# A change to a kernel

A Trainium2 kernel in Tile for eight cores. Each change is traced through the code before it is run; then its result is given, and at the end why.

## The inputs

From the reference program:

~~~python
D_MODEL = 2048
BATCH = 1
SEQ = 256
DEPTH = 2
GRID_W = 64
CTX_LEN = 256
EXPAND = 2
D_INNER = EXPAND * D_MODEL
A_WIDTH = D_INNER // 2
H_A = 8
DV_A = A_WIDTH // H_A
DK_A = DV_A // 2
QK_WIDTH = H_A * DK_A
B_WIDTH = D_INNER - A_WIDTH
G_B = 8
GB_DIM = B_WIDTH // G_B
EVEN_IN = 2 * QK_WIDTH + 2 * A_WIDTH + 2 * B_WIDTH
C_WIDTH = D_INNER
ODD_IN = 4 * C_WIDTH
CONV_W = 3
CHUNK = 128
ROPE_BASE = 10000.0
EPS = 1e-6
N_EVEN = (DEPTH + 1) // 2
N_ODD = DEPTH // 2
kernel_name = "hybrid_retnet_fnet_shortconv_prefix_dit"
_drawn_inputs = setup_float32
def setup_float32(seed: int = 0) -> dict:
    key = jax.random.key(0)
    ks = jax.random.split(key, 15)
    def nrm(k, shape, scale):
        return jax.random.normal(k, shape, jnp.float32) * scale
    base = jnp.asarray(np.log(-np.log1p(-2.0 ** (-5.0 - np.arange(H_A)))), jnp.float32)
    return {
        'x': nrm(ks[0], (BATCH, SEQ, D_MODEL), 1.0),
        'c': nrm(ks[1], (BATCH, D_MODEL), 1.0),
        'ctx': nrm(ks[2], (BATCH, CTX_LEN, D_MODEL), 1.0),
        'c_ctx': nrm(ks[3], (D_MODEL,), 1.0),
        'ada_w': nrm(ks[4], (DEPTH, D_MODEL, 3 * D_MODEL), 0.5 * D_MODEL ** -0.5),
        'ada_b': nrm(ks[5], (DEPTH, 3 * D_MODEL), 0.02),
        'norm_w': 1.0 + nrm(ks[6], (DEPTH, D_MODEL), 0.02),
        'ev_w_in': nrm(ks[7], (N_EVEN, D_MODEL, EVEN_IN), D_MODEL ** -0.5),
        'ret_decay_logit': base[None, None, :] + nrm(ks[8], (N_EVEN, 2, H_A), 0.1),
        'fno_w': nrm(ks[9], (N_EVEN, G_B, GB_DIM, GB_DIM), GB_DIM ** -0.5),
        'ev_w_out': nrm(ks[10], (N_EVEN, D_INNER, D_MODEL), D_INNER ** -0.5),
        'od_w_in': nrm(ks[11], (N_ODD, D_MODEL, ODD_IN), D_MODEL ** -0.5),
        'conv_w': nrm(ks[12], (N_ODD, CONV_W, C_WIDTH), CONV_W ** -0.5),
        'od_w_out': nrm(ks[13], (N_ODD, C_WIDTH, D_MODEL), C_WIDTH ** -0.5),
        'final_norm_w': 1.0 + nrm(ks[14], (D_MODEL,), 0.02),
    }
def setup_float32(seed=0):
    import zlib
    import numpy as np
    out = dict(_drawn_inputs(seed))
    spreads = {}
    factors = {'norm_w': 4.967, 'final_norm_w': 2.785}
    for name, (base, spread) in spreads.items():
        noise = np.random.default_rng([zlib.crc32(name.encode()), seed]).standard_normal(out[name].shape)
        drawn = base * np.exp(spread * noise) if base else spread * noise
        out[name] = __import__('jax').numpy.asarray(drawn.astype(out[name].dtype))
    for name, factor in factors.items():
        out[name] = (out[name] * factor).astype(out[name].dtype)
    return out
def setup_inputs():
    return {k: jnp.asarray(v).astype(jnp.bfloat16) for k, v in setup_float32(0).items()}
~~~

## The kernel

This version passes the check below. Lines that stand in the diff are not repeated here, as marked.

~~~python
import numpy as np
import ml_dtypes
import concourse.bass as bass
import concourse.tile as tile
from concourse import mybir
from concourse.kernels.custom_comms.mesh import (
    tile_mesh_allgather_device,
    tile_mesh_alltoall_device,
)
BF = mybir.dt.bfloat16
F32 = mybir.dt.float32
I32 = mybir.dt.int32
ACTF = mybir.ActivationFunctionType
ALU = mybir.AluOpType
AX = ("core_a", "core_b", "hbm")
GROUPS = [list(range(8))]
EPS = 1e-6
D = 2048
NC = 16
SYNC = mybir.DependencyInfo(mybir.DependencyClass.Sync, mybir.DependencyReason.DATA)
def input_shard_spec():
    return {
        "norm_w": (None, AX),
        "ret_decay_logit": (None, None, AX),
        "fno_w": (None, AX, None, None),
        "conv_w": (None, None, AX),
        "od_w_out": (None, AX, None),
    }
def _consts():
    p = np.arange(128)
    cols = {}
    out = []
    pos = 0
    def add(name, a):
        nonlocal pos
        a = np.asarray(a, np.float32).reshape(128, -1)
        cols[name] = (pos, pos + a.shape[1])
        pos += a.shape[1]
        out.append(a)
    add("perm", np.eye(128)[(p + 64) % 128])
    t = np.arange(256)
    inv = 10000.0 ** (-np.arange(32) / 32.0)
    ang = np.concatenate([(t // 64)[:, None] * inv, (t % 64)[:, None] * inv], -1).T
    add("cos", np.concatenate([np.cos(ang), np.cos(ang)], 0))
    add("sin", np.concatenate([-np.sin(ang), np.sin(ang)], 0))
# ... lines 46 to 68 stand in the diff
    def PS(shape=(128, 512), dt=F32):
        return pp.tile(list(shape), dt, name="ps", tag="ps")
    def mm(o, lhsT, rhs, start, stop):
        nc.tensor.matmul(o, lhsT, rhs, start=start, stop=stop)
    chain = []
    def wl(dst, src, depth=4):
        ins_ = nc.sync.dma_start(out=dst, in_=src)
        if len(chain) >= depth:
            tc.add_manual_dep(ins_.ins, chain[-depth].ins.name, SYNC, reason="bounded queue")
        chain.append(ins_)
    def load_cols(dst, w, c0, n, pieces=4):
        s = w[:, bass.ds(pid * n + c0, n)].rearrange("(k p) n -> p k n", p=128)
# ... lines 81 to 115 stand in the diff
    adaw = {}
# ... lines 117 to 145 stand in the diff
        out=identf[:], in_=identf[:], pattern=[[-1, 128]], compare_op=ALU.is_equal, fill=0.0, base=0,
        channel_multiplier=1,
    )
    identb = T([128, 128], BF, "identb")
    nc.vector.tensor_copy(identb[:], identf[:])
    ident = identb[:]
    lnk = T([128, 1], F32, "lnk")
    nc.vector.memset(lnk[:], float(-0.5 * np.log(128.0)))
    rel = T([128, 2, 256], F32, "rel", tag="t2a")
    nc.gpsimd.iota(
        rel[:], [[-128, 2], [1, 256]], base=0, channel_multiplier=-1, allow_small_or_imprecise_dtypes=True
    )
    tio = T([128, 256], F32, "tio", tag="t1a")
    nc.gpsimd.iota(tio[:], [[1, 256]], base=1, channel_multiplier=0, allow_small_or_imprecise_dtypes=True)
    jio = T([128, 2], F32, "jio")
    nc.gpsimd.iota(jio[:], [[128, 2]], base=0, channel_multiplier=1, allow_small_or_imprecise_dtypes=True)
    pst = PS((128, 48), BF)
    nc.tensor.transpose(pst[:, :], stage[:, :], ident[0:48, 0:48])
    scT = T([128, NC, 2], BF, "scT")
    vecs = T([128, 16], F32, "vecs")
    chalf = T([128, 32], F32, "chalf")
    cth = T([128, 32], F32, "cth")
    nc.scalar.activation(cth[:], pst[:, 0:32], ACTF.Tanh, scale=0.5)
    nc.vector.tensor_scalar(chalf[:], pst[:, 0:32], 0.5, None, ALU.mult)
    nc.vector.tensor_copy(vecs[:], pst[:, 32:48])
    nc.vector.scalar_tensor_tensor(
        scT[:].rearrange("p k s -> p s k"), cth[:].rearrange("p (s k) -> p s k", s=2), 1.0,
# ... lines 173 to 214 stand in the diff
    nc.vector.tensor_scalar(tio2[:], tio[:], -1.0, 257.0, ALU.mult, ALU.add)
# ... lines 216 to 226 stand in the diff
            o = ps0[:, (2 * s + j) * 2 : (2 * s + j) * 2 + 2]
# ... lines 228 to 303 stand in the diff
            pr[name] = PS()
            mm(pr[name][:, 0:256], C("perm"), raw[name][:], True, True)
        for name in ("k", "q"):
            t1 = T([128, 256], F32, name + "t1", tag="t1a")
            nc.vector.tensor_tensor(t1[:], raw[name][:], C("cos"), ALU.mult)
            t2 = T([128, 256], F32, name + "t2", tag="t1b")
            nc.vector.tensor_tensor(t2[:], pr[name][:, 0:256], C("sin"), ALU.mult)
            rot[name] = T([128, 256], BF, name + "r")
            nc.vector.tensor_tensor(rot[name][:], t1[:], t2[:], ALU.add)
        qs = T([128, 2, 256], BF, "qs")
        for d in range(2):
            nc.vector.tensor_tensor(qs[:, d, :], rot["q"][:], xif[:, d, :], ALU.mult)
        fcs = C("fcs").rearrange("p (k c) -> p k c", k=2)
        G = T([128, 2, 2, 256], BF, "G", tag="t2a")
        for ct in range(2):
            ps = PS()
            for half in range(2):
                for k in range(2):
                    mm(
                        ps[:, half * 256 : half * 256 + 256],
                        fcs[:, k, half * 256 + ct * 128 : half * 256 + ct * 128 + 128], fno[:, k, :], k == 0, k == 1,
                    )
            nc.scalar.mul(G[:, ct, 0, :], ps[:, 0:256], 1.0 / 256)
            nc.scalar.mul(G[:, ct, 1, :], ps[:, 256:512], -1.0 / 256)
        A = T([128, 2, 512], BF, "A", tag="t2b")
        for ct in range(2):
            ps = PS()
# ... lines 331 to 354 stand in the diff
            for ct in range(2):
                for half in range(2):
                    mm(
                        poy[tt][:, 256:512], A[:, ct, half * 256 + tt * 128 : half * 256 + tt * 128 + 128],
                        G[:, ct, half, :], n == 0, n == 3,
                    )
                    n += 1
        st = T([128, 2, 256], BF, "st")
        psS = PS()
        for d in range(2):
            for tt in range(2):
                mm(psS[:, d * 256 : d * 256 + 256], kcs[:, tt, d, :], vc[:, tt, :], tt == 0, tt == 1)
        nc.scalar.copy(st[:].rearrange("p a b -> p (a b)"), psS[:])
        def gates(tt, lo, hi, ps):
            for k in range(lo, hi):
                mm(ps[:], hx[:, k, tt * 128 : tt * 128 + 128], win[:, k, 768:1280], k == 0, k == NC - 1)
        yc, sg = {}, {}
        def gate_out(tt, ps):
            sg[tt] = T([128, 512], BF, "sg", tag="sg", bufs=2)
            nc.scalar.activation(sg[tt][:], ps[:], ACTF.Silu)
            yc[tt] = T([128, 512], BF, "yc", tag="yc", bufs=2)
            nc.vector.tensor_tensor(yc[tt][:, 256:512], poy[tt][:, 256:512], sg[tt][:, 256:512], ALU.mult)
            nc.vector.scalar_tensor_tensor(
                yc[tt][:, 0:256], poy[tt][:, 0:256], rso[:, tt : tt + 1], sg[tt][:, 0:256], ALU.mult, ALU.mult
            )
        pga = [PS(), PS()]
        gates(0, 0, 6, pga[0])
        oss = T([128, 2], F32, "oss")
        for tt in range(2):
            s = slice(tt * 128, tt * 128 + 128)
            for jt in range(2):
# ... lines 386 to 396 stand in the diff
                nc.tensor.transpose(pt[:, k * 128 : k * 128 + 128], y[:, k * 128 : k * 128 + 128], ident)
            yt = T([128, 4, 128], BF, "yt", tag=tag)
            nc.vector.tensor_copy(yt[:].rearrange("p a b -> p (a b)"), pt[:])
            return yt
        def outproj(yt, w, part, qs_):
            for q in qs_:
                ps = PS()
                for k in range(4):
                    mm(ps[:], yt[:, k, :], w(k)[:, q * 512 : q * 512 + 512], k == 0, k == 3)
                o = part[:, q * 512 : q * 512 + 512]
                if q % 2:
# ... lines 408 to 457 stand in the diff
            for key in keys:
                for j in range(2):
                    for k in range(NC):
                        mm(
                            ps[:, n : n + 1], adaw[key][:, k, j * 128 : j * 128 + 128], scT[:, k, 0:1],
                            k == 0, k == NC - 1,
# ... lines 464 to 544 stand in the diff
    for k in range(4):
        for g in range(2):
            wl(
                wo1[k // 2][:, k % 2, g * 1024 : g * 1024 + 1024],
# ... lines 549 to 565 stand in the diff
            s1[h] = T([128, 512], BF, "s1", tag=("t1a", "t1b")[h])
            nc.scalar.activation(s1[h][:], ps[:], ACTF.Silu)
            pc = PS()
            for w, m in enumerate((C("prv"), ident, C("nxt"))):
                mm(pc[:], m, zw[h][:, w, :], w == 0, w == 2)
            cs[h] = T([128, 512], F32, "cs", tag=("t2c", "t2d")[h])
            nc.vector.tensor_tensor(cs[h][:], pc[:], s1[h][:], ALU.mult)
        psa = ada_cols([(1, 2)])
        col2 = T([128, 2], F32, "col2")
        nc.vector.tensor_tensor(col2[:], psa[:, 0:2], vecs[:, 10:12], ALU.add)
# ... lines 576 to 582 stand in the diff
            nc.vector.tensor_tensor(y1[h][:], ps[:], cs[h][:], ALU.mult)
        y_mul(0, ps)
        ps = proj1(odb, 0, 1, 0, 8)
# ... lines 586 to 608 stand in the diff
~~~

## The check

Each version is built for the chip and then run in the instruction-level simulator with its race detector on. The run must end, and the outputs must be finite and agree with the reference within bounds. A version can fail by a data race, a semaphore race, a deadlock, NaN or inf, wrong values, a read of memory that it has not written, or a refusal by the build. The simulator fills memory that was never written with NaN and refuses most reads of bytes that still belong to an earlier tile. Tile gives a tile its slot at its first write; tiles of one tag take their slots in the order in which the code first writes them, while other ready work may be reordered; a deadlock over slots is found when the kernel is built. The race detector takes semaphore waits and drains, with what follows from them, as order. Queue order serves between TensorE's matmuls and transposes, except in the row-tile case below; on another engine it does not order a compute instruction's write after an earlier compute instruction's read, whatever the distance. It also counts as data races, when nothing orders them, two engines on one PSUM bank and 32-partition quadrant, reads included; two matmuls from different row tiles of one tiling mode into one bank and quadrant; and two Pool instructions in which different Q7 cores both read or both write the same 16 partitions, the cores being counted from each operand's start partition. A wait on an engine's compute instruction covers its earlier compute instructions. Most reads of SBUF or PSUM bytes last written under another tensor's name are refused, padding included.

## Change 1, to the kernel above

~~~diff
--- before.py
+++ after.py
@@ -46,23 +46,24 @@
     j = np.arange(2)[None, :] * 128 + p[:, None]
     w = 2 * np.pi * (j[:, :, None] * t[None, None, :] % 256) / 256.0
     add("fcs", np.concatenate([np.cos(w), np.sin(w)], 2))
-    add("blk", (p[:, None] % 16) == (p[None, :] % 16))
     band = np.zeros((128, 240))
     band[p, 112 + p % 16] = 1
     add("band", band)
     add("prv", (p[:, None] == p[None, :] - 1) & (p[None, :] % 64 != 0))
     add("nxt", (p[:, None] == p[None, :] + 1) & (p[None, :] % 64 != 63))
-    return np.concatenate(out, 1).astype(ml_dtypes.bfloat16), cols
+    blk = ((p[:, None] % 16) == (p[None, :] % 16)).astype(np.float32)
+    return np.concatenate(out, 1).astype(ml_dtypes.bfloat16), cols, blk
 def kernel(tc, ins, outs):
     nc = tc.nc
-    carr, ccol = _consts()
+    carr, ccol, blk = _consts()
     cdram = nc.inline_tensor(carr, name="kconst")
+    bdram = nc.inline_tensor(blk, name="kblk")
     ET = mybir.EngineType
     with tc.sbuf_pool(name="sb", bufs=1) as sb, tc.psum_pool(name="ps", bufs=8) as pp, tc.manual_schedule(
-        engines={ET.PE, ET.DVE, ET.Activation, ET.SP}
+        engines={ET.PE, ET.DVE, ET.Activation, ET.SP, ET.Pool}
     ):
-        _body(tc, nc, ins, outs[0], sb, pp, cdram, ccol)
-def _body(tc, nc, ins, out, sb, pp, cdram, ccol):
+        _body(tc, nc, ins, outs[0], sb, pp, cdram, bdram, ccol)
+def _body(tc, nc, ins, out, sb, pp, cdram, bdram, ccol):
     pid = nc.sync.partition_id()
     def T(shape, dt, name, **kw):
         return sb.tile(shape, dt, name=name, **kw)
@@ -81,35 +82,52 @@
         st = NC // pieces
         for i in range(pieces):
             wl(dst[:, i * st : (i + 1) * st, :], s[:, i * st : (i + 1) * st, :])
-    def rsqrt(y, ss, n, tmp):
-        x, b = tmp
-        nc.vector.tensor_scalar(x, ss, 1.0 / n, EPS, ALU.mult, ALU.add)
-        nc.vector.tensor_scalar(y.bitcast(I32), x.bitcast(I32), -0.5, 1597463007.0, ALU.mult, ALU.add)
-        for _ in range(2):
-            nc.vector.scalar_tensor_tensor(b, y, -0.5, y, ALU.mult, ALU.mult)
-            nc.vector.tensor_tensor(b, b, x, ALU.mult)
-            nc.vector.scalar_tensor_tensor(y, b, 1.5, y, ALU.add, ALU.mult)
-    def rms(ss, n, nm, w=1):
-        t = [T([128, w], F32, nm + str(i)) for i in range(3)]
-        rsqrt(t[0][:], ss, n, (t[1][:], t[2][:]))
-        return t[0]
+    def rms(ss, nm, w=1):
+        t = T([128, w], F32, nm)
+        u = T([128, w], F32, nm + "e")
+        nc.vector.tensor_scalar(u[:], ss, EPS, None, ALU.add)
+        nc.gpsimd.tensor_tensor(t[:], u[:], mhalf[:, 0:w], ALU.pow)
+        return t
+    mhalf = T([128, 2], F32, "mhalf")
+    nc.vector.memset(mhalf[:], -0.5)
+    holder = {}
+    def gather(sem, dst, src, pattern, sizes=None):
+        cc = holder["cc"]
+        inc = cc.remote_dma_broadcast_einops(dst, src, remote_sem=cc.sems[sem], repeat=pattern, sizes=sizes)
+        cc.wait_inc(cc.sems[sem], inc, acquire=[dst])
+    def a2a(sem, dst, src, pattern="R (S i) f -> S (R i) f"):
+        cc = holder["cc"]
+        inc = cc.remote_dma_broadcast_einops(dst, src, remote_sem=cc.sems[sem], rearrange=pattern)
+        cc.wait_inc(cc.sems[sem], inc, acquire=[dst])
     mod0 = T([128, 8, 8], F32, "mod0")
-    mod1 = T([128, 768], F32, "mod1")
+    mod1 = T([128, 8, 4], F32, "mod1")
+    g0r = T([128, 256], F32, "g0r")
+    call = T([128, 8, NC, 32], BF, "call", tag="b")
     rx0 = [T([128, D], BF, f"rx0{h}", tag=f"rx{h}") for h in range(2)]
     h1all = [T([128, 8, NC, 16], BF, f"h1all{h}") for h in range(2)]
+    block1 = tc.collective(
+        replica_groups=GROUPS, sems=8,
+        shared_outs=[
+            mod0[:], call[:], g0r[:], mod1[:], rx0[0][:], rx0[1][:], h1all[0][:], h1all[1][:]
+        ],
+    )
+    holder["cc"] = block1.__enter__()
     cst = T([128, ccol["nxt"][1]], BF, "cst")
     def C(name):
         a, b = ccol[name]
         return cst[:, a:b]
     stage = T([48, 128], BF, "stage")
     xin = T([128, 2, D], BF, "xin", tag="a")
-    cin = T([128, 2, D], BF, "cin", tag="b")
+    xown = T([128, 2, 256], BF, "xown")
+    cown = T([128, 2, 256], BF, "cown")
+    blkf = T([128, 128], F32, "blkf")
     lgraw = T([128, 2], BF, "lgraw")
     nc.scalar.dma_start(out=xin[:, 0, :], in_=ins["x"][0, 0:128, :])
     nc.scalar.dma_start(out=stage[0:16, :], in_=ins["c"][0, :].rearrange("(k p) -> k p", p=128))
     nc.scalar.dma_start(out=stage[16:32, :], in_=ins["c_ctx"][:].rearrange("(k p) -> k p", p=128))
     nc.scalar.dma_start(out=stage[44:48, :], in_=ins["norm_w"][:, :].rearrange("l (j p) -> (l j) p", p=128))
     nc.scalar.dma_start(out=xin[:, 1, :], in_=ins["x"][0, 128:256, :])
+    nc.scalar.dma_start(out=blkf[:], in_=bdram[:, :])
     nc.scalar.dma_start(out=lgraw[:], in_=ins["ret_decay_logit"][0, :, 0].partition_broadcast(128))
     adab = ins["ada_b"][:, :].rearrange("l (s n) -> (l s) n", s=3)[:, bass.ds(pid * 256, 256)]
     nc.sync.dma_start(out=stage[32:44, :], in_=adab.rearrange("a (j p) -> a j p", p=128))
@@ -117,29 +135,43 @@
     def load_ada(l, s):
         adaw[l, s] = T([128, NC, 256], BF, f"ada{l}{s}", tag="ada", bufs=3)
         load_cols(adaw[l, s][:], ins["ada_w"][l], s * D, 256)
+    xd = nc.dram_tensor("xown_rows", [2, 128, 256], BF)
+    cd = nc.dram_tensor("cown_rows", [2, 128, 256], BF)
     load_ada(0, 1)
+    for h in range(2):
+        nc.sync.dma_start(
+            out=cd[h, :, :].rearrange("(q i) f -> q i f", q=8),
+            in_=ins["ctx"][0, bass.ds(pid * 32 + 16 * h, 16), :].rearrange("i (q f) -> q i f", q=8),
+        )
     load_ada(0, 0)
+    nc.sync.dma_start(out=cown[:], in_=cd[:, :, :].rearrange("h p f -> p h f"))
     win = T([128, NC, 1280], BF, "win", tag="win")
     wi = ins["ev_w_in"][0]
+    load_cols(win[:, :, 128:384], wi, 2048, 256)
+    load_cols(win[:, :, 384:640], wi, 6144, 256)
     load_cols(win[:, :, 0:128], wi, 1024, 128, 2)
     load_cols(win[:, :, 640:768], wi, 0, 128, 2)
-    load_cols(win[:, :, 128:384], wi, 2048, 256)
-    for h in range(2):
-        for g in range(2):
-            wl(cin[:, h, g * 1024 : g * 1024 + 1024], ins["ctx"][0, 128 * h : 128 * h + 128, g * 1024 : g * 1024 + 1024])
-    load_cols(win[:, :, 384:640], wi, 6144, 256)
     wl(cst[:], cdram[:, :])
     fno = T([128, 2, 256], BF, "fno")
     wl(fno[:], ins["fno_w"][0, 0].rearrange("(k p) n -> p k n", p=128))
-    xd = nc.dram_tensor("xown_rows", [2, 128, 256], BF)
-    for h in range(2):
-        wl(
-            xd[h, :, :].rearrange("(q i) f -> q i f", q=8),
-            ins["x"][0, bass.ds(pid * 16 + 128 * h, 16), :].rearrange("i (q f) -> q i f", q=8),
-        )
     load_cols(win[:, :, 768:1024], wi, 4096, 256)
     load_cols(win[:, :, 1024:1280], wi, 8192, 256)
+    for h in range(2):
+        nc.sync.dma_start(
+            out=xd[h, :, :].rearrange("(q i) f -> q i f", q=8),
+            in_=ins["x"][0, bass.ds(pid * 16 + 128 * h, 16), :].rearrange("i (q f) -> q i f", q=8),
+        )
     load_ada(0, 2)
+    nc.sync.dma_start(out=xown[:], in_=xd[:, :, :].rearrange("h p f -> p h f"))
+    wo0 = T([128, 4, D], BF, "wo0", tag="wo")
+    for k in range(4):
+        for g in range(2):
+            wl(
+                wo0[:, k, g * 1024 : g * 1024 + 1024],
+                ins["ev_w_out"][0][
+                    bass.ds(pid * 256 + (k // 2) * 2048 + (k % 2) * 128, 128), g * 1024 : g * 1024 + 1024
+                ],
+            )
     identf = T([128, 128], F32, "identf")
     nc.gpsimd.memset(identf[:], 1.0)
     nc.gpsimd.affine_select(
@@ -173,42 +205,32 @@
         chalf[:].rearrange("p (s k) -> p s k", s=2), ALU.add, ALU.mult,
     )
     xnT = T([128, NC, 256], BF, "xnT", tag="c")
-    cnT = T([128, NC, 256], BF, "cnT", tag="d")
     junk = T([128, D], BF, "junk", tag="junk")
     junk2 = T([128, D], BF, "junk2", tag="junk2")
     xss = T([128, 2], F32, "xss")
     css = T([128, 2], F32, "css")
-    def sumsq_act(src, h, ss):
-        nc.scalar.activation(junk[:], src[:, h, :], ACTF.Square, accum_out=ss[:, h : h + 1])
-    def sumsq_dve(src, h, ss):
-        nc.vector.scalar_tensor_tensor(
-            junk2[:], src[:, h, :], 1.0, src[:, h, :], ALU.mult, ALU.mult, accum_out=ss[:, h : h + 1]
-        )
-    def norm_scale(src, h, ss, nm):
-        rs = rms(ss[:, h : h + 1], D, nm + f"rs{h}")
-        nc.vector.tensor_scalar(src[:, h, :], src[:, h, :], rs[:], None, ALU.mult)
-    def norm_T(src, dst, h):
+    RD = float(D) ** -0.5
+    def norm_T(h):
         for g in range(2):
             pt = PS((128, 1024), BF)
             for c in range(8):
                 nc.tensor.transpose(
-                    pt[:, 128 * c : 128 * c + 128], src[:, h, (8 * g + c) * 128 : (8 * g + c + 1) * 128], ident
+                    pt[:, 128 * c : 128 * c + 128], xin[:, h, (8 * g + c) * 128 : (8 * g + c + 1) * 128], ident
                 )
-            o = dst[:, 8 * g : 8 * g + 8, 128 * h : 128 * h + 128]
+            o = xnT[:, 8 * g : 8 * g + 8, 128 * h : 128 * h + 128]
             i = pt[:].rearrange("p (c t) -> p c t", c=8)
             if g:
                 nc.scalar.copy(o, i)
             else:
                 nc.vector.tensor_copy(o, i)
-    sumsq_act(xin, 0, xss)
-    norm_scale(xin, 0, xss, "x")
-    norm_T(xin, xnT, 0)
-    sumsq_dve(xin, 1, xss)
-    norm_scale(xin, 1, xss, "x")
+    xrs = {}
+    for h in range(2):
+        nc.scalar.activation(junk[:], xin[:, h, :], ACTF.Square, scale=RD, accum_out=xss[:, h : h + 1])
+        xrs[h] = rms(xss[:, h : h + 1], f"xrs{h}")
+    nc.vector.tensor_scalar(xin[:, 0, :], xin[:, 0, :], xrs[0][:], None, ALU.mult)
+    norm_T(0)
     lg = T([128, 2], F32, "lg")
     nc.scalar.activation(lg[:], lgraw[:], ACTF.Exp)
-    nc.vector.tensor_scalar_mul(lg[:], lg[:], -1.0)
-    zfb = T([128, 2, 2], F32, "zfb")
     jio2 = T([128, 2], F32, "jio2")
     nc.vector.tensor_scalar(jio2[:], jio[:], -1.0, 255.0, ALU.mult, ALU.add)
     tio2 = T([128, 256], F32, "tio2", tag="t1b")
@@ -216,11 +238,24 @@
     relf = rel[:].rearrange("p a b -> p (a b)")
     rneg = T([128, 512], F32, "rneg", tag="t2b")
     nc.vector.tensor_scalar(rneg[:], relf, -1.0, 0.0, ALU.mult, ALU.max)
+    nc.vector.tensor_scalar_mul(lg[:], lg[:], -1.0)
+    nc.vector.tensor_scalar(xin[:, 1, :], xin[:, 1, :], xrs[1][:], None, ALU.mult)
+    zfb = T([128, 2, 2], F32, "zfb")
     nc.scalar.activation(zfb[:, 0, :], jio2[:], ACTF.Exp, scale=lg[:, 0:1], bias=lnk[:])
     nc.scalar.activation(zfb[:, 1, :], jio[:], ACTF.Exp, scale=lg[:, 1:2], bias=lnk[:])
     xif = T([128, 2, 256], F32, "xif", tag="t2d")
     nc.scalar.activation(xif[:, 0, :], tio[:], ACTF.Exp, scale=lg[:, 0:1])
     nc.scalar.activation(xif[:, 1, :], tio2[:], ACTF.Exp, scale=lg[:, 1:2])
+    nc.vector.tensor_scalar(relf, relf, 0.0, lg[:, 0:1], ALU.max, ALU.mult)
+    nc.vector.scalar_tensor_tensor(relf, rneg[:], lg[:, 1:2], relf, ALU.mult, ALU.add)
+    dmat = T([128, 512], F32, "dmat", tag="t2c")
+    nc.scalar.activation(dmat[:], relf, ACTF.Exp, bias=lnk[:])
+    warm = T([128, 1], F32, "warm")
+    nc.scalar.activation(warm[:], lnk[:], ACTF.Silu)
+    for h in range(2):
+        nc.vector.scalar_tensor_tensor(
+            junk2[:, 0:256], cown[:, h, :], 1.0 / D, cown[:, h, :], ALU.mult, ALU.mult, accum_out=css[:, h : h + 1]
+        )
     ps0 = PS((128, 8))
     for s in (1, 0):
         for j in range(2):
@@ -228,76 +263,83 @@
             for k in range(NC):
                 mm(o, adaw[0, s][:, k, j * 128 : j * 128 + 128], scT[:, k, :], k == 0, k == NC - 1)
     pack0 = T([128, 2, 4], F32, "pack0")
-    for j in range(2):
-        nc.vector.tensor_scalar(
-            pack0[:, j, 0:2], ps0[:, (2 + j) * 2 : (2 + j) * 2 + 2], vecs[:, 2 + j : 3 + j], 1.0, ALU.add, ALU.add
-        )
-        nc.vector.tensor_scalar(pack0[:, j, 2:4], ps0[:, j * 2 : j * 2 + 2], vecs[:, j : j + 1], None, ALU.add)
-    for j in range(2):
-        nc.vector.tensor_scalar(pack0[:, j, 0:2], pack0[:, j, 0:2], vecs[:, 12 + j : 13 + j], None, ALU.mult)
-    holder = {}
-    def gather(sem, dst, src, pattern, sizes=None):
-        cc = holder["cc"]
-        inc = cc.remote_dma_broadcast_einops(dst, src, remote_sem=cc.sems[sem], repeat=pattern, sizes=sizes)
-        cc.wait_inc(cc.sems[sem], inc, acquire=[dst])
-    def a2a(sem, dst, src, pattern="R (S i) f -> S (R i) f"):
-        cc = holder["cc"]
-        inc = cc.remote_dma_broadcast_einops(dst, src, remote_sem=cc.sems[sem], rearrange=pattern)
-        cc.wait_inc(cc.sems[sem], inc, acquire=[dst])
-    with tc.collective(
-        replica_groups=GROUPS, sems=6,
-        shared_outs=[mod0[:], mod1[:], rx0[0][:], rx0[1][:], h1all[0][:], h1all[1][:]],
-    ) as cc:
-        holder["cc"] = cc
+    a0 = ps0[:, 4:8].rearrange("p (j v) -> p j v", j=2)
+    s0 = ps0[:, 0:4].rearrange("p (j v) -> p j v", j=2)
+    def vb(i):
+        return vecs[:, i : i + 2].unsqueeze(2).to_broadcast([128, 2, 2])
+    nc.vector.scalar_tensor_tensor(pack0[:, :, 0:2], a0, 1.0, vb(2), ALU.add, ALU.add)
+    nc.vector.tensor_tensor(pack0[:, :, 2:4], s0, vb(0), ALU.add)
+    nc.vector.tensor_tensor(pack0[:, :, 0:2], pack0[:, :, 0:2], vb(12), ALU.mult)
+    if True:
         gather(0, mod0[:], pack0[:].rearrange("p a b -> p (a b)"), "R P F -> S P R F")
         m0 = mod0[:].rearrange("p r (j v) -> p (r j) v", j=2)
-        norm_T(xin, xnT, 1)
-        nc.vector.tensor_scalar(relf, relf, 0.0, lg[:, 0:1], ALU.max, ALU.mult)
-        nc.vector.scalar_tensor_tensor(relf, rneg[:], lg[:, 1:2], relf, ALU.mult, ALU.add)
-        dmat = T([128, 512], F32, "dmat", tag="t2c")
-        nc.scalar.activation(dmat[:], relf, ACTF.Exp, bias=lnk[:])
-        warm = T([128, 1], F32, "warm")
-        nc.scalar.activation(warm[:], lnk[:], ACTF.Silu)
-        def modulate(dst, src, v):
+        psq = PS()
+        mm(psq[:, 0:2], blkf[:], css[:], True, True)
+        crs = rms(psq[:, 0:2], "crs", 2)
+        norm_T(1)
+        for h in range(2):
+            nc.vector.tensor_scalar(cown[:, h, :], cown[:, h, :], crs[:, h : h + 1], None, ALU.mult)
+        cT = T([128, NC, 32], BF, "cT")
+        pt = PS((128, 512), BF)
+        for h in range(2):
+            for f in range(2):
+                nc.tensor.transpose(
+                    pt[:, (2 * h + f) * 128 : (2 * h + f + 1) * 128], cown[:, h, f * 128 : f * 128 + 128], ident
+                )
+        for h in range(2):
+            nc.vector.tensor_copy(
+                cT[:, :, 16 * h : 16 * h + 16].rearrange("p (q f) i -> p f q i", f=2),
+                pt[:, 256 * h : 256 * h + 256].rearrange("p (f q i) -> p f q i", f=2, q=8),
+            )
+        gather(1, call[:].rearrange("p r c t -> p r (c t)"), cT[:].rearrange("p c t -> p (c t)"), "R P F -> S P R F")
+        def modulate(dst, src, v, act):
             for c in range(NC):
-                if c in (2, 5, 8, 10, 13, 15):
+                if c in act:
                     nc.scalar.activation(
-                        dst[:, c, :], src[:, c, :], ACTF.Identity, scale=m0[:, c, v : v + 1],
-                        bias=m0[:, c, 2 + v : 3 + v],
+                        dst(c), src(c), ACTF.Identity, scale=m0[:, c, v : v + 1], bias=m0[:, c, 2 + v : 3 + v],
                     )
                 else:
                     nc.vector.tensor_scalar(
-                        dst[:, c, :], src[:, c, :], m0[:, c, v : v + 1], m0[:, c, 2 + v : 3 + v], ALU.mult, ALU.add
+                        dst(c), src(c), m0[:, c, v : v + 1], m0[:, c, 2 + v : 3 + v], ALU.mult, ALU.add
                     )
         hx = T([128, NC, 256], BF, "hx", tag="a")
-        modulate(hx, xnT, 0)
+        modulate(lambda c: hx[:, c, :], lambda c: xnT[:, c, :], 0, (1, 4, 7, 10, 13))
+        vu = T([128, 2, 512], BF, "vu")
+        def proj_vu(col):
+            ps = [PS(), PS()]
+            for k in range(NC):
+                for tt in range(2):
+                    mm(
+                        ps[tt][:, 0:256], hx[:, k, tt * 128 : tt * 128 + 128], win[:, k, 128 + col : 384 + col],
+                        k == 0, k == NC - 1,
+                    )
+            for tt in range(2):
+                nc.scalar.copy(vu[:, tt, col : col + 256], ps[tt][:, 0:256])
         raw = {}
-        for name, col in (("k", 0), ("q", 640)):
+        def proj_kq(name, col):
             ps = PS()
             for k in range(NC):
                 mm(ps[:, 0:256], win[:, k, col : col + 128], hx[:, k, :], k == 0, k == NC - 1)
             raw[name] = T([128, 256], BF, name + "raw")
             nc.scalar.copy(raw[name][:], ps[:, 0:256])
-        vu = T([128, 2, 512], BF, "vu")
-        def proj_vu(col):
+        proj_vu(0)
+        proj_vu(256)
+        proj_kq("k", 0)
+        hc = T([128, NC, 256], BF, "hc", tag="d")
+        modulate(
+            lambda c: hc[:, c, :].rearrange("p (r t) -> p r t", r=8), lambda c: call[:, :, c, :], 1, (1, 4, 7, 10, 13)
+        )
+        kcs = T([128, 2, 2, 128], BF, "kcs")
+        vc = T([128, 2, 256], BF, "vc")
+        psk = [PS(), PS()]
+        for k in range(NC):
             for tt in range(2):
-                ps = PS()
-                for k in range(NC):
-                    mm(
-                        ps[:, 0:256], hx[:, k, tt * 128 : tt * 128 + 128], win[:, k, 128 + col : 384 + col],
-                        k == 0, k == NC - 1,
-                    )
-                nc.scalar.copy(vu[:, tt, col : col + 256], ps[:, 0:256])
-        proj_vu(0)
-        sumsq_act(cin, 0, css)
-        sumsq_dve(cin, 1, css)
-        norm_scale(cin, 0, css, "c")
-        norm_T(cin, cnT, 0)
-        norm_scale(cin, 1, css, "c")
-        norm_T(cin, cnT, 1)
-        hc = T([128, NC, 256], BF, "hc", tag="b")
-        modulate(hc, cnT, 1)
-        proj_vu(256)
+                mm(psk[tt][:, 0:384], hc[:, k, tt * 128 : tt * 128 + 128], win[:, k, 0:384], k == 0, k == NC - 1)
+        for tt in range(2):
+            for d in range(2):
+                nc.vector.tensor_scalar(kcs[:, tt, d, :], psk[tt][:, 0:128], zfb[:, d, tt : tt + 1], None, ALU.mult)
+            nc.scalar.copy(vc[:, tt, :], psk[tt][:, 128:384])
+        proj_kq("q", 640)
         rot = {}
         pr = {}
         for name in ("k", "q"):
@@ -331,24 +373,11 @@
             for tt in range(2):
                 mm(ps[:], vu[:, tt, 256 + ct * 128 : 256 + ct * 128 + 128], fcs[:, tt, :], tt == 0, tt == 1)
             nc.scalar.copy(A[:, ct, :], ps[:])
-        kcs = T([128, 2, 2, 128], BF, "kcs")
-        vc = T([128, 2, 256], BF, "vc")
         sd = T([128, 2, 256], BF, "sd")
-        for tt in range(2):
-            ps = PS()
-            for k in range(NC):
-                mm(ps[:, 0:384], hc[:, k, tt * 128 : tt * 128 + 128], win[:, k, 0:384], k == 0, k == NC - 1)
-            for d in range(2):
-                nc.vector.tensor_scalar(kcs[:, tt, d, :], ps[:, 0:128], zfb[:, d, tt : tt + 1], None, ALU.mult)
-            nc.scalar.copy(vc[:, tt, :], ps[:, 128:384])
-            if tt == 0:
-                psc = PS()
-                for jt in range(2):
-                    mm(
-                        psc[:, jt * 256 : jt * 256 + 256], rot["k"][:, jt * 128 : jt * 128 + 128], rot["q"][:],
-                        True, True,
-                    )
-                nc.vector.tensor_tensor(sd[:].rearrange("p a b -> p (a b)"), psc[:], dmat[:], ALU.mult)
+        psc = PS()
+        for jt in range(2):
+            mm(psc[:, jt * 256 : jt * 256 + 256], rot["k"][:, jt * 128 : jt * 128 + 128], rot["q"][:], True, True)
+        nc.vector.tensor_tensor(sd[:].rearrange("p a b -> p (a b)"), psc[:], dmat[:], ALU.mult)
         poy = [PS(), PS()]
         for tt in range(2):
             n = 0
@@ -386,11 +415,11 @@
                 mm(poy[tt][:, 0:256], sd[:, jt, s], vu[:, jt, 0:256], jt == 0, False)
             for d in range(2):
                 mm(poy[tt][:, 0:256], qs[:, d, s], st[:, d, :], False, d == 1)
-            nc.scalar.activation(junk[:, 0:256], poy[tt][:, 0:256], ACTF.Square, accum_out=oss[:, tt : tt + 1])
-        rso = rms(oss[:], 256, "rso", 2)
+            nc.scalar.activation(junk[:, 0:256], poy[tt][:, 0:256], ACTF.Square, scale=1.0 / 16,
+                                 accum_out=oss[:, tt : tt + 1])
+        rso = rms(oss[:], "rso", 2)
         gates(0, 6, NC, pga[0])
         gate_out(0, pga[0])
-        gates(1, 0, 10, pga[1])
         def y_T(y, tag):
             pt = PS((128, 512), BF)
             for k in range(4):
@@ -408,50 +437,23 @@
                     nc.scalar.copy(o, ps[:])
                 else:
                     nc.vector.tensor_copy(o, ps[:])
-        yt0 = y_T(yc[0], "kcs")
-        gates(1, 10, NC, pga[1])
-        gate_out(1, pga[1])
-        load_ada(1, 1)
-        load_ada(1, 0)
-        wo0 = T([128, 4, D], BF, "wo0", tag="wo")
-        for k in range(4):
-            for g in range(2):
-                wl(
-                    wo0[:, k, g * 1024 : g * 1024 + 1024],
-                    ins["ev_w_out"][0][
-                        bass.ds(pid * 256 + (k // 2) * 2048 + (k % 2) * 128, 128), g * 1024 : g * 1024 + 1024
-                    ],
-                )
-        xown = T([128, 2, 256], BF, "xown")
-        for h in range(2):
-            wl(xown[:, h, :], xd[h, :, :])
-        odc = T([128, NC, 512], BF, "odc", tag="odc")
-        odw = ins["od_w_in"][0]
-        load_cols(odc[:], odw, 4096, 512, 8)
-        cwr = T([128, 3, 512], BF, "cwr")
-        wl(cwr[:], ins["conv_w"][0].partition_broadcast(128))
-        odB = T([128, NC, 1024], BF, "odB", tag="win")
-        load_cols(odB[:, :, 512:1024], odw, 8192, 512, 8)
-        load_cols(odB[:, :, 0:512], odw, 12288, 512, 8)
-        fnr = T([16, 256], BF, "fnr")
-        wl(fnr[:], ins["final_norm_w"][bass.ds(pid * 256, 256)].partition_broadcast(16))
-        blkf = T([128, 128], F32, "blkf")
-        nc.vector.tensor_copy(blkf[:], C("blk"))
         ab, _ = ccol["band"]
         def sel(q):
             return cst[:, ab + 112 - 16 * q : ab + 240 - 16 * q]
-        def total(r):
-            ps = PS()
-            for q in range(8):
+        def total(r, ps=None, qs_=range(8)):
+            ps = ps or PS()
+            for q in qs_:
                 mm(ps[:, 0:256], sel(q), r[:, q * 256 : q * 256 + 256], q == 0, q == 7)
             return ps
-        def token_rms(x, nm):
+        def mean_sq(x, nm):
             s2 = T([128, 1], F32, "s2" + nm)
             sq = T([128, 256], BF, "sq" + nm, tag="sq", bufs=2)
-            nc.scalar.activation(sq[:], x, ACTF.Square, accum_out=s2[:])
+            nc.scalar.activation(sq[:], x, ACTF.Square, scale=RD, accum_out=s2[:])
+            return s2
+        def token_rms(s2, nm):
             ps = PS()
             mm(ps[:, 0:1], blkf[:], s2[:], True, True)
-            return rms(ps[:, 0:1], D, "tr" + nm)
+            return rms(ps[:, 0:1], "tr" + nm)
         def ada_cols(keys):
             ps = PS((128, 8))
             n = 0
@@ -464,81 +466,118 @@
                         )
                     n += 1
             return ps
-        def rows(cols, n, out_):
-            for b in range(0, n, 4):
-                ps = PS((16, 512))
-                m = min(4, n - b)
-                for v in range(m):
-                    mm(
-                        ps[:, v * 128 : v * 128 + 128], cols[:, b + v : b + v + 1].to_broadcast([128, 16]), identf[:],
-                        True, True,
-                    )
-                nc.scalar.copy(out_[:, b * 128 : (b + m) * 128], ps[:, 0 : m * 128])
-        psa = ada_cols([(0, 2), (1, 1), (1, 0)])
-        col1 = T([128, 6], F32, "col1")
-        nc.vector.tensor_tensor(col1[:, 0:2], psa[:, 0:2], vecs[:, 4:6], ALU.add)
-        nc.vector.scalar_tensor_tensor(col1[:, 2:4], psa[:, 2:4], 1.0, vecs[:, 8:10], ALU.add, ALU.add)
-        nc.vector.tensor_tensor(col1[:, 4:6], psa[:, 4:6], vecs[:, 6:8], ALU.add)
-        nc.vector.tensor_tensor(col1[:, 2:4], col1[:, 2:4], vecs[:, 14:16], ALU.mult)
+        def rows(cols, out_):
+            ps = PS((16, 512))
+            for v in range(2):
+                mm(ps[:, v * 128 : v * 128 + 128], cols[:, v : v + 1].to_broadcast([128, 16]), identf[:], True, True)
+            nc.scalar.copy(out_, ps[:, 0:256])
+        psa = ada_cols([(0, 2)])
+        col0 = T([128, 2], F32, "col0")
+        nc.vector.tensor_tensor(col0[:], psa[:, 0:2], vecs[:, 4:6], ALU.add)
+        gates(1, 0, 8, pga[1])
+        yt0 = y_T(yc[0], "kcs")
+        pack0g = T([16, 256], F32, "pack0g")
+        rows(col0, pack0g[:])
+        gather(2, g0r[:], pack0g[:], "R p f -> S (R p) f")
+        part = [T([128, D], BF, f"part0{h}", tag="bd"[h]) for h in range(2)]
+        def w0(k):
+            return wo0[:, k, :]
+        outproj(yt0, w0, part[0], range(4))
+        a2a(4, rx0[0][:], part[0][:])
+        gates(1, 8, NC, pga[1])
+        gate_out(1, pga[1])
+        load_ada(1, 1)
+        load_ada(1, 0)
+        odc = T([128, NC, 512], BF, "odc", tag="odc")
+        odw = ins["od_w_in"][0]
+        load_cols(odc[:], odw, 4096, 512, 8)
+        cwr = T([128, 3, 512], BF, "cwr")
+        wl(cwr[:], ins["conv_w"][0].partition_broadcast(128))
+        odB = T([128, NC, 1024], BF, "odB", tag="win")
+        load_cols(odB[:, :, 512:1024], odw, 8192, 512, 8)
+        load_cols(odB[:, :, 0:512], odw, 12288, 512, 8)
+        fnr = T([16, 256], BF, "fnr")
+        wl(fnr[:], ins["final_norm_w"][bass.ds(pid * 256, 256)].partition_broadcast(16))
+        load_ada(1, 2)
+        psa = ada_cols([(1, 1), (1, 0)])
+        pack1 = T([128, 4], F32, "pack1")
+        nc.vector.scalar_tensor_tensor(pack1[:, 0:2], psa[:, 0:2], 1.0, vecs[:, 8:10], ALU.add, ALU.add)
+        nc.vector.tensor_tensor(pack1[:, 2:4], psa[:, 2:4], vecs[:, 6:8], ALU.add)
+        nc.vector.tensor_tensor(pack1[:, 0:2], pack1[:, 0:2], vecs[:, 14:16], ALU.mult)
         yt1 = y_T(yc[1], "vc")
-        part = T([128, D], BF, "part00", tag="b")
-        w0 = lambda k: wo0[:, k, :]
-        outproj(yt0, w0, part, (0,))
-        pack1 = T([16, 768], F32, "pack1")
-        rows(col1, 6, pack1)
-        gather(1, mod1[:], pack1[:], "R p f -> S (R p) f")
-        outproj(yt0, w0, part, (1, 2, 3))
-        a2a(2, rx0[0][:], part[:])
-        part = T([128, D], BF, "part01", tag="d")
-        outproj(yt1, w0, part, (0, 1, 2, 3))
-        a2a(3, rx0[1][:], part[:])
+        gather(3, mod1[:], pack1[:], "R p f -> S p R f")
+        outproj(yt1, w0, part[1], (0, 1))
         x1s = []
-        h1c = [T([128, NC, 128], BF, f"h1c{h}", tag="ac"[h]) for h in range(2)]
-        for h in range(2):
-            psy = total(rx0[h])
+        def residual(psy, h):
             x1 = T([128, 256], F32, f"x1{h}")
-            nc.vector.tensor_tensor(x1[:], psy[:, 0:256], mod1[:, 0:256], ALU.mult)
+            nc.vector.tensor_tensor(x1[:], psy[:, 0:256], g0r[:], ALU.mult)
             nc.vector.tensor_tensor(x1[:], x1[:], xown[:, h, :], ALU.add)
             x1s.append(x1)
-            r1 = token_rms(x1[:], f"a{h}")
-            h1 = T([128, 256], F32, "h1", tag=("t1a", "t1b")[h])
-            nc.vector.scalar_tensor_tensor(h1[:], x1[:], r1[:], mod1[:, 256:512], ALU.mult, ALU.mult)
-            h1b = T([128, 256], BF, f"h1b{h}")
-            nc.vector.tensor_tensor(h1b[:], h1[:], mod1[:, 512:768], ALU.add)
+            return mean_sq(x1[:], f"a{h}")
+        def send_n1(s2, h):
+            r1 = token_rms(s2, f"a{h}")
+            n1 = T([128, 256], BF, f"n1{h}")
+            nc.vector.tensor_scalar(n1[:], x1s[h][:], r1[:], None, ALU.mult)
+            return n1
+        def send_n1T(n1, h):
             pt = PS((128, 256), BF)
             for f in range(2):
-                nc.tensor.transpose(pt[:, f * 128 : f * 128 + 128], h1b[:, f * 128 : f * 128 + 128], ident)
-            h1T = T([128, NC, 16], BF, f"h1T{h}")
+                nc.tensor.transpose(pt[:, f * 128 : f * 128 + 128], n1[:, f * 128 : f * 128 + 128], ident)
+            n1T = T([128, NC, 16], BF, f"n1T{h}")
             nc.vector.tensor_copy(
-                h1T[:].rearrange("p (q f) i -> p f q i", f=2), pt[:].rearrange("p (f q i) -> p f q i", f=2, q=8)
+                n1T[:].rearrange("p (q f) i -> p f q i", f=2), pt[:].rearrange("p (f q i) -> p f q i", f=2, q=8)
             )
             gather(
-                4 + h, h1all[h][:].rearrange("p r c i -> p r (c i)"), h1T[:].rearrange("p c i -> p (c i)"),
+                6 + h, h1all[h][:].rearrange("p r c i -> p r (c i)"), n1T[:].rearrange("p c i -> p (c i)"),
                 "R P F -> S P R F",
             )
-        def contiguous(h):
-            for b in range(4):
-                o = h1c[h][:, 4 * b : 4 * b + 4, :].rearrange("p c (r i) -> p c r i", r=8)
-                i = h1all[h][:, :, 4 * b : 4 * b + 4, :].rearrange("p r c i -> p c r i")
-                if b % 2:
-                    nc.scalar.copy(o, i)
+        psy = total(rx0[0])
+        s20 = residual(psy, 0)
+        outproj(yt1, w0, part[1], (2, 3))
+        a2a(5, rx0[1][:], part[1][:])
+        n10 = send_n1(s20, 0)
+        send_n1T(n10, 0)
+        psy = total(rx0[1])
+        s21 = residual(psy, 1)
+        h1c = [T([128, NC, 128], BF, f"h1c{h}", tag="ac"[h]) for h in range(2)]
+        def modulate1(h):
+            for c in range(NC):
+                o = h1c[h][:, c, :].rearrange("p (r i) -> p r i", r=8)
+                i = h1all[h][:, :, c, :]
+                a = mod1[:, c // 2, c % 2 : c % 2 + 1]
+                b = mod1[:, c // 2, 2 + c % 2 : 3 + c % 2]
+                if c % 3 == 1:
+                    nc.scalar.activation(o, i, ACTF.Identity, scale=a, bias=b)
                 else:
-                    nc.vector.tensor_copy(o, i)
+                    nc.vector.tensor_scalar(o, i, a, b, ALU.mult, ALU.add)
         def proj1(w, col, h, lo=0, hi=NC, ps=None):
             ps = ps or PS()
             for k in range(lo, hi):
                 mm(ps[:], h1c[h][:, k, :], w[:, k, col : col + 512], k == 0, k == NC - 1)
             return ps
         cg, z, zw, cs, y1 = {}, {}, {}, {}, {}
-        for h in range(2):
-            contiguous(h)
-            ps = proj1(odc, 0, h)
+        def cg_out(h, ps):
             cg[h] = T([128, 512], BF, "cg", tag="sg", bufs=2)
             nc.scalar.copy(cg[h][:], ps[:])
+        def z_out(h, ps):
+            z[h] = T([128, 512], BF, "z", tag="yc", bufs=2)
+            nc.vector.tensor_tensor(z[h][:], ps[:], cg[h][:], ALU.mult)
+            zw[h] = T([128, 4, 512], BF, "zw", tag=("junk", "junk2")[h])
+            for w in range(3):
+                nc.vector.tensor_tensor(zw[h][:, w, :], z[h][:], cwr[:, w, :], ALU.mult)
+        n11 = send_n1(s21, 1)
+        modulate1(0)
+        ps = proj1(odc, 0, 0, 0, 8)
+        send_n1T(n11, 1)
+        proj1(odc, 0, 0, 8, NC, ps)
+        cg_out(0, ps)
+        z_out(0, proj1(odB, 512, 0))
+        modulate1(1)
+        cg_out(1, proj1(odc, 0, 1))
+    block1.__exit__(None, None, None)
     g1r = T([128, 512], F32, "g1r")
     rx1 = [T([128, D], BF, f"rx1{h}", tag=f"rx{h}") for h in range(2)]
     oall = T([128, 2, 8, 256], BF, "oall", tag="odc")
-    load_ada(1, 2)
     odb = T([128, NC, 512], BF, "odb", tag="wo")
     load_cols(odb[:], odw, 0, 512, 8)
     wo1 = [T([128, 2, D], BF, f"wo1{k}", tag="ada", bufs=3) for k in range(2)]
@@ -549,17 +588,11 @@
                 ins["od_w_out"][0, 128 * k : 128 * k + 128, g * 1024 : g * 1024 + 1024],
             )
     with tc.collective(
-        replica_groups=GROUPS, sems=5,
-        shared_outs=[g1r[:], rx1[0][:], rx1[1][:], oall[:, 0, :, :], oall[:, 1, :, :]],
+        replica_groups=GROUPS, sems=6,
+        shared_outs=[g1r[:], rx1[0][:], rx1[1][:, 0:1024], rx1[1][:, 1024:2048], oall[:, 0, :, :], oall[:, 1, :, :]],
     ) as cc:
         holder["cc"] = cc
-        for h in range(2):
-            ps = proj1(odB, 512, h)
-            z[h] = T([128, 512], BF, "z", tag="yc", bufs=2)
-            nc.vector.tensor_tensor(z[h][:], ps[:], cg[h][:], ALU.mult)
-            zw[h] = T([128, 4, 512], BF, "zw", tag=("junk", "junk2")[h])
-            for w in range(3):
-                nc.vector.tensor_tensor(zw[h][:, w, :], z[h][:], cwr[:, w, :], ALU.mult)
+        z_out(1, proj1(odB, 512, 1))
         s1 = {}
         for h in range(2):
             ps = proj1(odB, 0, h)
@@ -576,7 +609,7 @@
         pack2 = T([16, 512], F32, "pack2")
         nc.vector.tensor_copy(pack2[:, 256:512], fnr[:])
         ps = proj1(odb, 0, 0)
-        rows(col2, 2, pack2)
+        rows(col2, pack2[:, 0:256])
         gather(0, g1r[:], pack2[:], "R p f -> S (R p) f")
         def y_mul(h, ps):
             y1[h] = T([128, 512], BF, "y1", tag=("t2a", "t2b")[h])
@@ -586,23 +619,29 @@
         yt0 = y_T(y1[0], "kcs")
         proj1(odb, 0, 1, 8, NC, ps)
         y_mul(1, ps)
-        w1 = lambda k: wo1[k // 2][:, k % 2, :]
+        def w1(k):
+            return wo1[k // 2][:, k % 2, :]
         parts = [T([128, D], BF, f"part1{h}", tag="bd"[h]) for h in range(2)]
         outproj(yt0, w1, parts[0], (0, 1))
         yt1 = y_T(y1[1], "vc")
         outproj(yt0, w1, parts[0], (2, 3))
         a2a(1, rx1[0][:], parts[0][:])
-        outproj(yt1, w1, parts[1], (0, 1, 2, 3))
-        a2a(2, rx1[1][:], parts[1][:])
-        for h in range(2):
-            psz = total(rx1[h])
+        for g in range(2):
+            outproj(yt1, w1, parts[1], (2 * g, 2 * g + 1))
+            s = slice(1024 * g, 1024 * g + 1024)
+            a2a(2 + g, rx1[1][:, s], parts[1][:, s])
+        def finish_half(h, psz):
             x2 = T([128, 256], F32, "x2", tag=("t1a", "t1b")[h])
             nc.vector.tensor_tensor(x2[:], psz[:, 0:256], g1r[:, 0:256], ALU.mult)
             nc.vector.tensor_tensor(x2[:], x2[:], x1s[h][:], ALU.add)
-            r2 = token_rms(x2[:], f"b{h}")
+            s2 = mean_sq(x2[:], f"b{h}")
+            nc.vector.tensor_tensor(x2[:], x2[:], g1r[:, 256:512], ALU.mult)
+            r2 = token_rms(s2, f"b{h}")
             o2 = T([128, 256], BF, f"o2{h}")
-            nc.vector.scalar_tensor_tensor(o2[:], x2[:], r2[:], g1r[:, 256:512], ALU.mult, ALU.mult)
-            gather(3 + h, oall[:, h, :, :], o2[:], "R (q i) f -> S (R i) q f", {"q": 8, "i": 16})
+            nc.vector.tensor_scalar(o2[:], x2[:], r2[:], None, ALU.mult)
+            gather(4 + h, oall[:, h, :, :], o2[:], "R (q i) f -> S (R i) q f", {"q": 8, "i": 16})
             nc.sync.dma_start(
                 out=out[0, 128 * h : 128 * h + 128, :], in_=oall[:, h, :, :].rearrange("p q f -> p (q f)")
             )
+        finish_half(0, total(rx1[0]))
+        finish_half(1, total(rx1[1]))
~~~

### Trace

1. Hunks in order.
- `_consts`: `blk` leaves the bf16 constants and returns as fp32. `bdram` is new, and Pool joins the manual engines.
- `rms`: the DVE Newton steps become an add plus a Pool `ALU.pow` with `mhalf`. `block1` is entered early with 8 semaphores. New `call` takes tag `b`; `g0r` is new; `mod1` becomes [128,8,4].
- Loads: `cin` becomes `cown` through DRAM `cd`. The `xd`/`xown` DMAs leave the `wl` chain, and `wo0` loads early.
- Norms are folded into scales; `zfb` and `dmat` move.
- `pack0` is built with broadcasts. `psq`, `crs`, `cT` and the gather into `call` are new; `hc` takes tag `d`.
- Projections are reordered, with `psk` as two banks.
- The layer boundary gets `pack0g`, `pack1`, `modulate1`, `send_n1` and `send_n1T`.
- Block 2 has 6 semaphores, `rx1[1]` goes in halves, and `finish_half` is new.

2. Constants. `blkf` is [128,128] fp32 from a [128,128] fp32 inline tensor, one DMA on the Act queue, under its own name. No `C("blk")` remains. `band`, `prv` and `nxt` take positions from `pos`, so `ccol["nxt"][1]` still sizes `cst`.

3. `rms`. `u = ss + EPS` on DVE may read PSUM (`psq`, `ps[:,0:1]`) and writes SBUF. Pool then reads only `u` and `mhalf[:,0:w]`, w = 1 or 2, both SBUF; the Trainium skill's PSUM page bars Pool from PSUM, and no Pool operand is there. `mhalf` is [128,2], memset before any call. Scales: `RD`² = 1/2048 inside Square, 1/D for `css`, (1/16)² = 1/256 for `oss`; each sum is a mean before EPS is added. Whether Pool accepts `ALU.pow` the Trainium skill does not say; the operand shapes and memories are ordinary.

4. Do Pool operations collide? `identf`, the iotas and every `pow` start at partition 0, so core k always has partitions 16k to 16k+15. No cross-core overlap arises among them.

5. Can Pool order hang? Taking the strictest reading, that each `wait_inc` blocks Pool: enter, memset/select/iotas, `xrs0`, `xrs1`, gather 0 and wait, `crs`, gather 1 and wait, `rso`, gather 2, a2a 4, gather 3, a2a 5, `tra0`, gather 6, `tra1`, gather 7. Gather 0 needs `pack0`, from `ps0` and `vecs`, not `crs`. Gather 1 needs `cT`, which needs `crs`, ahead of it. a2a 4 needs `yc[0]`, which needs `rso`, ahead. a2a 5 needs `part[1]`, which is made from `yc[1]` and so needs `rso` too, ahead.
`tra1` precedes gather 7 and its `n11` transpose. In the code `send_n1T(n10,0)` issues gather 6 before `send_n1(s21,1)`; `s21` needs only `rx0[1]`. All eight cores send i before waiting i, so no ring closes.

6. Semaphores. Block 1 uses 0 mod0, 1 call, 2 g0r, 3 mod1, 4 and 5 rx0, 6 and 7 h1all: eight, each once. Block 2 uses 0, 1, 2 and 3 (`2 + g`), 4 and 5 (`4 + h`): six, each once. Within a block, no count is shared between transfers.

7. DRAM round trip. `cd` is written by two plain `nc.sync.dma_start`; then four `wl` pieces of `load_ada(0,0)`; then `cown` reads `cd`. What orders read after write? The chain does not: its `chain[-4]` entries here are the `load_ada(0,1)` pieces. Queue order does not either, since the Trainium skill's DMA page says two DMAs on one queue are unordered. Previously the `xd` read came dozens of `wl` calls after its write, so the chain ordered it. What remains is the framework's dependency tracking of these accesses by tensor; it tracks RAW for each instruction and generates the semaphores. Both sides are ordinary traced DMAs naming `cd`. This is the weakest closure, since the tracking is described for tiles. The same applies to `xd` and `xown`.

8. `cown` indices. Rows `pid*32+16h..+16`; pid 7, h 1 gives 240 to 255, inside 256. Partition is q*16+i, so `blkf` sums equal p%16, all eight feature blocks of one token. The transpose puts column q*16+i at chunk f; `cT[:, 2q+f, 16h+i]` is feature q*256+f*128+p. Both `h` halves fill all 32 columns. `call[p,r,c,t]` is token 32r+t, and `hc` splits 256 as (r=8, t=32). This agrees.

9. `pack0`. `ps0[:,4:8]` holds s=1 as (j,v); `vb(2)` gives `vecs[2+j]`, `vb(12)` the norm weights, and s=0 uses `vb(0)`. At most one PSUM input each. Matches the removed loops.

10. Tag `b`. `call` is 8*16*32*2 = 8192 bytes; `part[0]` takes the slot inside block 1. Could a remote write still arrive? Sem 1 is waited in full before `hc` reads `call`, and `hc` is consumed before `part[0]`, so none is pending. Would `block1.__exit__` touch `call` and hold its slot, closing a cycle? Its body is not printed; `wait_inc(..., acquire=[dst])` hands the buffer back locally. No printed line accesses `call` later. Tag `d`: `hc`, `part[1]`, `parts[1]`, in written order.

11. Other slots. `ada`: (0,1), (0,0), (0,2); then (1,1) and (1,0) after `ps0`'s reads, and (1,2) after `ada_cols([(0,2)])`, already ahead on PE. `wo1` takes the two freed by `ada_cols([(1,1),(1,0)])`. `odB` waits for `win`, last read in `gates(1,8,NC)`; that needs `wo0`, loaded much earlier on SP. `h1c` follows `hx` and `xnT` after their last reads. `sg`/`yc` pairs are rewritten after `gate_out(1)` and `outproj(yt1)`.

12. PSUM. Worst stretch: `poy` two, `psS`, `pga[0]`, then `pga[1]` with transients; below eight. `pga[1]` takes its bank only at `gates(1,0,8)`. DVE and Act both read `psk[tt]`, one tile, so the bank tracker orders them.

13. Layer 1. `mod1[:, c//2, c%2]` is scale and `2+c%2` is shift; `pack1[:,0:2]` uses `vecs` 8:10 and 14:16, and the shift 6:8. `g0r` partition r*16+i holds features of block r, matching `total`. `n1` is normalised before the gather and modulated after it, per chunk: algebraically the old `h1`. `rows` writes 256 columns, and `pack2` is filled by `fnr` and `rows`.

14. Tail. The halves of `rx1[1]` are both acquired before `total(rx1[1])`. In `finish_half`, Act squares `x2` before DVE rescales it in place; the tracker orders that pair. Space: the 3 KiB `mod1` and `pack1` shrink to small tiles, more than offsetting `cown`, `cT`, `g0r` and `pack0g`.

15. Weighing. No certain fault was found. Ranked risks: `call`'s slot reused inside its collective (a build deadlock), then the unchained `cd` read (a race). The riskiest new access is `cown`'s read of `cd`, closed by the tracked RAW on that tensor between `out=cd[h, :, :]` and `in_=cd[:, :, :]`. The forecast is a pass.

Verdict before the run: it passes the check (chance of passing: 71 in 100).

### Result

The version passed the check.

## Why change 1 passed

A near version was refused by the build:

~~~text
ValueError: I-344 (InstTensorScalarPtr): ins[0], tensor 'ps_340', is in PSUM, which the Pool engine (nc.gpsimd) cannot read or write, and the compiler refuses it. Issue this instruction on nc.vector or nc.scalar, or give it a tensor in SBUF
~~~

From that version to this one:

~~~diff
--- before.py
+++ after.py
@@ -86,5 +86,5 @@
         t = T([128, w], F32, nm)
         u = T([128, w], F32, nm + "e")
-        nc.gpsimd.tensor_scalar(u[:], ss, EPS, None, ALU.add)
+        nc.vector.tensor_scalar(u[:], ss, EPS, None, ALU.add)
         nc.gpsimd.tensor_tensor(t[:], u[:], mhalf[:, 0:w], ALU.pow)
         return t
~~~

The change moves the reciprocal root onto Pool, and the easiest place to break it is the operand feeding it. Two callers of `rms` pass PSUM: `crs = rms(psq[:, 0:2], "crs", 2)` and `rms(ps[:, 0:1], "tr" + nm)`. Pool may not read or write PSUM; this rule stands on the Trainium skill's PSUM page and in the message.

The line that keeps the version legal is `nc.vector.tensor_scalar(u[:], ss, EPS, None, ALU.add)`. The Vector engine reads `ss` wherever it lies and writes `u`, an SBUF tile. The Pool line that follows reads only `u[:]` and `mhalf[:, 0:w]` and writes `t[:]`, all in SBUF.

The near version differs in that one engine name. With `nc.gpsimd.tensor_scalar`, the build refused an `InstTensorScalarPtr` whose `ins[0]`, `ps_340`, is in PSUM. The message does not name the call; the tile name `ps` fits both PSUM callers, and `psq` is likely, as the first of them in the code. Calls with `xss` or `oss` pass SBUF and could not raise this message.

The build and the simulator also accepted `ALU.pow` on Pool. Its behaviour on a chip was not run.

The trace in hindsight. The forecast was right. Step 3 decided it: DVE takes the PSUM operand and Pool sees only SBUF.

Step 5 assumed, as its "strictest reading", that each wait blocks Pool. By default `wait_inc` executes nothing and holds no engine, so the assumption was stricter than needed and its conclusion stands.

Step 5 overstates one point: `s21` does not need only `rx0[1]`, since `residual` also reads `g0r` and `xown`. Both are filled by transfers written earlier in the code, so the order it argues for holds. The list in step 12, "`poy` two, `psS`, `pga[0]`", is sound.

The pass settles, for the simulator, the doubts on `ALU.pow`, on the `cd` read left open in step 7, and on the slot of `call` in step 10. Steps 7 and 10 rested on unprinted tracking and on the unprinted exit of the collective.

To carry over. When a change moves part of a helper to Pool, check the memory of every caller's operand: one that may lie in PSUM must first go through the Vector or Scalar engine into SBUF.
